# A change to a kernel

A Trainium2 kernel in Tile. Each change is traced through the code before it is run; then its result is given, and at the end why.

## The inputs

From the reference program:

~~~python
D_MODEL = 1024
BATCH = 1
SEQ = 256
DEPTH = 2
D_MIX = D_MODEL
CONV_DIM = D_MIX // 4
CONV_K = 3
MLA_HEADS = 8
MLA_NOPE = 64
MLA_ROPE = 32
MLA_V = 64
MLA_Q_RANK = 384
MLA_KV_RANK = 256
LRU_DIM = D_MIX // 4
LRU_BLOCKS = 4
LRU_BW = LRU_DIM // LRU_BLOCKS
LRU_CONV_K = 4
LRU_C = 8.0
ROPE_THETA = 10000.0
Q_BLOCK = 128
D_FF = 3584
N_EXPERTS = 8
TOP_K = 2
N_DENSE = (DEPTH + 1) // 2
N_MOE = DEPTH // 2
DN_ALPHA = (2.0 * DEPTH) ** 0.25
DN_BETA = (8.0 * DEPTH) ** -0.25
LN_EPS = 1e-5
RMS_EPS = 1e-6
IN_SPLITS = (CONV_DIM, CONV_DIM, CONV_DIM, MLA_Q_RANK, MLA_KV_RANK, MLA_ROPE, LRU_DIM, LRU_DIM)
D_IN = sum(IN_SPLITS)
MIX_SPLITS = (CONV_DIM, MLA_HEADS * MLA_V, LRU_DIM)
kernel_name = "hymba_style_conv_mla_rglru_moe_encoder"
~~~

The reference program's inputs, by name, type and shape:

~~~text
x: float32 [1, 256, 1024]
ln_in_g: float32 [1024]
ln_in_b: float32 [1024]
w_in: float32 [2, 1024, 1952]
conv_w: float32 [2, 3, 256]
q_norm_g: float32 [2, 384]
w_uq: float32 [2, 384, 768]
kv_norm_g: float32 [2, 256]
w_ukv: float32 [2, 256, 1024]
lru_conv_w: float32 [2, 4, 256]
lru_conv_b: float32 [2, 256]
lru_wa: float32 [2, 2, 4, 64, 64]
lru_ba: float32 [2, 2, 256]
lru_wi: float32 [2, 2, 4, 64, 64]
lru_bi: float32 [2, 2, 256]
lru_lam: float32 [2, 2, 256]
mix_norm_g: float32 [2, 1024]
w_out: float32 [2, 1024, 1024]
ln1_g: float32 [2, 1024]
ln1_b: float32 [2, 1024]
dense_w_gate: float32 [1, 1024, 3584]
dense_w_up: float32 [1, 1024, 3584]
dense_w_down: float32 [1, 3584, 1024]
moe_w_router: float32 [1, 1024, 8]
moe_w_gate: float32 [1, 8, 1024, 3584]
moe_w_up: float32 [1, 8, 1024, 3584]
moe_w_down: float32 [1, 8, 3584, 1024]
ln2_g: float32 [2, 1024]
ln2_b: float32 [2, 1024]
~~~

## The kernel

This version passes the check below. Parts that the changes do not touch are left out, as marked.

~~~python
from contextlib import ExitStack
import numpy as np
import concourse.bass as bass
import concourse.tile as tile
from concourse import mybir
from concourse._compat import with_exitstack
from concourse.masks import make_identity
F32 = mybir.dt.float32
F32R = mybir.dt.float32r
I32 = mybir.dt.int32
AF = mybir.ActivationFunctionType
OP = mybir.AluOpType
AX = mybir.AxisListType
P = 128
D = 1024
S = 256
NB = S // P
DC = D // P
HEADS = 8
EXPERTS = 8
FB = 7
ALPHA = 4.0 ** 0.25
LN_EPS = 1e-5
RMS_EPS = 1e-6
TILE = 2048
PIECE = 1024
PP_CONVW, PP_QG, PP_KVG, PP_LCW, PP_LCB = 0, 6, 9, 11, 19
HI_POOL = (1, 3, 5, 6, 7, 8, 10)
LO_POOL = (5,)
HI_POOL_MOE = ()
MIX_KINDS = [PIECE] * 4 + [0] + [PIECE] * 6 + [768] + [PIECE] * 2 + [768] + [PIECE] * 2 + [768] + [PIECE] * 2 + [768] + [PIECE] * 10
PP_BA, PP_BI, PP_LAM, PP_MG, PP_L = 21, 25, 29, 33, 41
PP_ROUTER = 2 * PP_L
PP_N = PP_ROUTER + DC * EXPERTS
RING = 7
PIECES = 5
class Pair:
    def __init__(self, hi, lo):
        self.hi, self.lo = hi, lo
    def __getitem__(self, key):
        return Pair(self.hi[key], self.lo[key] if self.lo is not None else None)
@with_exitstack
def hybrid_encoder_kernel(ctx, tc, x_in, pp_in, lnr_in, tab_in, wa_in, wm_in, out):
    nc = tc.nc
    V, A, G, T = nc.vector, nc.scalar, nc.gpsimd, nc.tensor
    consts = ctx.enter_context(tc.tile_pool(name="consts", bufs=1))
    ring = ctx.enter_context(tc.tile_pool(name="ring", bufs=RING))
    pieces = ctx.enter_context(tc.tile_pool(name="pieces", bufs=PIECES))
    state = ctx.enter_context(tc.tile_pool(name="state", bufs=1))
    small = ctx.enter_context(tc.tile_pool(name="small", bufs=4))
    psum = ctx.enter_context(tc.tile_pool(name="psum", bufs=8, space=bass.MemoryType.PSUM))
    def mm(dst, lhsT, rhs, start, stop):
        if isinstance(lhsT, Pair):
            terms = [(lhsT.hi, rhs.hi)]
            if rhs.lo is not None:
                terms.append((lhsT.hi, rhs.lo))
            if lhsT.lo is not None:
                terms.append((lhsT.lo, rhs.hi))
        else:
            terms = [(lhsT, rhs)]
        for i, (a, b) in enumerate(terms):
            T.matmul(dst, lhsT=a, rhs=b, start=start and i == 0,
                     stop=stop and i == len(terms) - 1, skip_group_check=True)
    def bank(name):
        return psum.tile([P, 512], F32, name=name, tag="bank")
    stream = [(wa_in, i) for i in range(wa_in.shape[0])] + [(wm_in, i) for i in range(wm_in.shape[0])]
    cursor = [0, None]
    ready = []
    hi_pool = {m + i for m in (0, 31 + 12 * FB) for i in HI_POOL}
    moe_first = 62 + 12 * FB
    lo_pool = {moe_first + 12 * b + i for b in range(EXPERTS * FB) for i in LO_POOL}
    hi_pool |= {moe_first + 12 * b + i for b in range(EXPERTS * FB) for i in HI_POOL_MOE}
    kinds = MIX_KINDS + [PIECE] * (12 * FB) + MIX_KINDS
    spare = {}
    def fresh():
        return ring.tile([P, TILE], F32, name="w", tag="w")
    def load_piece():
        i, k = divmod(cursor[0], TILE // PIECE)
        if k == 0:
            src, j = stream[i]
            cursor[1] = spare.pop(i, fresh)()
            nc.sync.dma_start(out=cursor[1], in_=src[j])
        cursor[0] += 1
        return cursor[1][:, k * PIECE:(k + 1) * PIECE]
    def ahead(n, low=None):
        while len(ready) < n and cursor[0] < 2 * len(stream):
            k = cursor[0]
            kind = kinds[k] if k < len(kinds) else PIECE
            src = load_piece()
            if kind == 0:
                ready.append(src)
                continue
            hi = pieces.tile([P, PIECE], F32R, name="hi", tag="hi")
            lo = pieces.tile([P, PIECE], F32R, name="lo", tag="lo")
            if k in hi_pool:
                G.tensor_scalar(hi[:, :kind], src[:, :kind], 1.0, 0.0, op0=OP.mult, op1=OP.add)
            else:
                A.copy(hi[:, :kind], src[:, :kind])
            w = Pair(hi, lo)
            w.todo = (lo[:, :kind], src[:, :kind], hi[:, :kind].bitcast(F32))
            if k in lo_pool:
                G.tensor_tensor(*w.todo, op=OP.subtract)
                w.todo = None
            ready.append(w)
        for w in ready[:n if low is None else low]:
            todo = getattr(w, "todo", None)
            if todo is not None:
                V.tensor_tensor(*todo, op=OP.subtract)
                w.todo = None
    def take(look=PIECES - 1):
        ahead(max(1, len(ready)), 1)
        w = ready.pop(0)
        ahead(look, max(0, look - 1))
        return w
    xs = []
    for b in range(NB):
        t = state.tile([P, D], F32, name=f"x{b}")
        nc.sync.dma_start(out=t, in_=x_in[b * P:(b + 1) * P, :])
        xs.append(t)
    lnp = ctx.enter_context(tc.tile_pool(name="lnp", bufs=1))
    rows = {}
    def load_rows(i, eng=nc.gpsimd):
        t = lnp.tile([P, 2 * D], F32, name="lnrows", tag="lnrows")
        for j in range(2):
            rows[i, j] = t[:, j * D:(j + 1) * D]
            eng.dma_start(out=rows[i, j], in_=lnr_in[2 * i + j:2 * i + j + 1, :].to_broadcast([P, D]))
    load_rows(0, nc.sync)
    pp = consts.tile([P, PP_N], F32, name="pp")
    nc.sync.dma_start(out=pp, in_=pp_in)
    tab = consts.tile([P, 2 * S + P], F32, name="tab")
    ident = consts.tile([P, P], F32, name="ident")
    make_identity(nc, ident)
    ones = consts.tile([P, P], F32, name="ones")
    G.memset(ones, 1.0)
    mhalf = consts.tile([P, 1], F32, name="mhalf")
    G.memset(mhalf, -0.5)
    stat = {}
    def half_stats(b, h):
        if h == 0:
            stat[b] = small.tile([P, 2, 6], F32, name="stats", tag="stats")
        V.bn_stats(stat[b][:, h, :], xs[b][:, h * 512:(h + 1) * 512])
    def scale_stats(b):
        mv = small.tile([P, 2], F32, name="mv", tag="mv")
        V.bn_aggr(mv, stat[b])
        ve = small.tile([P, 1], F32, name="ve", tag="ve")
        V.tensor_scalar_add(ve, mv[:, 1:2], LN_EPS)
        rstd = small.tile([P, 1], F32, name="rstd", tag="rstd")
        G.tensor_tensor(rstd, ve, mhalf, op=OP.pow)
        nmu = small.tile([P, 1], F32, name="nmu", tag="nmu")
        V.tensor_scalar_mul(nmu, mv[:, 0:1], -1.0)
        stat[b] = (mv, rstd, nmu)
    def centre(b, h, i):
        x = xs[b][:, h * 512:(h + 1) * 512]
        V.scalar_tensor_tensor(x, x, stat[b][0][:, 0:1], rows[i, 0][:, h * 512:(h + 1) * 512],
                               op0=OP.subtract, op1=OP.mult)
    def shift(b, h, i):
        x = xs[b][:, h * 512:(h + 1) * 512]
        V.scalar_tensor_tensor(x, x, stat[b][1], rows[i, 1][:, h * 512:(h + 1) * 512],
                               op0=OP.mult, op1=OP.add)
    def layer_norm(b, i):
        for h in range(2):
            half_stats(b, h)
        scale_stats(b)
        for h in range(2):
            centre(b, h, i)
            shift(b, h, i)
    def boundary(i, final=None, router=False):
        def stats(b):
            for h in range(2):
                if final is not None:
                    final(b, h)
                half_stats(b, h)
            scale_stats(b)
        if router:
            xf = state.tile([P, DC, S], F32, name="xT_f", tag="xT_hi")
            plg = bank("plg")
        else:
            hi = state.tile([P, DC, S], F32R, name="xT_hi", tag="xT_hi")
            lo = state.tile([P, DC, S], F32R, name="xT_lo", tag="xT_lo")
        banks = []
        def turn(b, q):
            if b == 0:
                banks.append(bank("xTp"))
            for k in range(2):
                T.transpose(banks[q][:, k * S + b * P:k * S + (b + 1) * P],
                            xs[b][:, (2 * q + k) * P:(2 * q + k + 1) * P], ident)
        def route(b):
            sl = slice(b * P, (b + 1) * P)
            for q in range(4):
                src = banks[q].rearrange("p (c t) -> p c t", c=2)[:, :, sl]
                if q % 2 == 0 or b == 0:
                    A.copy(xf[:, 2 * q:2 * q + 2, sl], src)
                else:
                    V.tensor_copy(xf[:, 2 * q:2 * q + 2, sl], src)
            for c in range(DC):
                w = pp[:, PP_ROUTER + c * EXPERTS:PP_ROUTER + (c + 1) * EXPERTS]
                T.matmul(plg[0:EXPERTS, sl], lhsT=w, rhs=xf[:, c, sl], start=b == 0 and c == 0,
                         stop=c == DC - 1, skip_group_check=True)
        def views(b, q):
            sl = slice(b * P, (b + 1) * P)
            return (banks[q].rearrange("p (c t) -> p c t", c=2)[:, :, sl],
                    hi[:, 2 * q:2 * q + 2, sl], lo[:, 2 * q:2 * q + 2, sl])
        def keep(q):
            src, dh, dl = views(1, q)
            A.copy(dh, src)
            V.tensor_tensor(dl, src, dh.bitcast(F32), op=OP.subtract)
        stats(0)
        if final is None:
            stats(1)
        x = xs[0][:, 512:]
        A.activation(x, x, AF.Identity, bias=stat[0][2])
        A.activation(x, x, AF.Copy, scale=stat[0][1])
        G.tensor_tensor(x, x, rows[i, 0][:, 512:], op=OP.mult)
        G.tensor_tensor(x, x, rows[i, 1][:, 512:], op=OP.add)
        centre(0, 0, i)
        shift(0, 0, i)
        if final is not None:
            stats(1)
        for q in range(4):
            turn(0, q)
            if router:
                continue
            src, dh, dl = views(0, q)
            y = state.tile([P, 2, P], F32, name="xTb", tag="xTb", bufs=4)
            A.copy(y, src)
            A.copy(dh, src)
            G.tensor_tensor(dl, y, dh.bitcast(F32), op=OP.subtract)
        if router:
            route(0)
        elif final is not None:
            ahead(2, 1)
        centre(1, 0, i)
        shift(1, 0, i)
        centre(1, 1, i)
        shift(1, 1, i)
        for q in range(4):
            turn(1, q)
        if router:
            route(1)
            return plg
        for q in range(4):
            keep(q)
        ahead(PIECES - 1, 2)
        return Pair(hi, lo)
    cdec = consts.tile([P, 8], F32, name="cdec")
    hbias = consts.tile([P, 2, 8], F32, name="hbias")
    def decay_consts():
        lam = consts.tile([P, 8], F32, name="lam")
        for l in range(2):
            o = l * PP_L
            V.tensor_scalar_mul(hbias[:, l, :], pp[:, o + PP_BA:o + PP_BA + 8], 0.5)
            V.tensor_scalar_mul(lam[:, 4 * l:4 * l + 4], pp[:, o + PP_LAM:o + PP_LAM + 4], -1.0)
        na = consts.tile([P, 8], F32, name="nabs")
        V.tensor_scalar_mul(na, lam, -1.0)
        V.tensor_tensor(na, na, lam, op=OP.min)
        base = consts.tile([P, 1], F32, name="ebase")
        V.memset(base, float(np.e))
        t = consts.tile([P, 8], F32, name="texp")
        G.tensor_tensor(t, base.to_broadcast([P, 8]), na, op=OP.pow)
        s = consts.tile([P, 8], F32, name="sat")
        V.tensor_scalar_add(s, t, 2.0)
        V.reciprocal(s, s)
        V.tensor_tensor(s, s, t, op=OP.mult)
        z = consts.tile([P, 8], F32, name="zat")
        V.tensor_tensor(z, s, s, op=OP.mult)
        acc = consts.tile([P, 8], F32, name="accat")
# ... lines 267 to 269 left out
        V.scalar_tensor_tensor(acc, acc, 1.0, s, op0=OP.add, op1=OP.mult)
        V.tensor_scalar(lam, lam, 0.0, 2.0, op0=OP.max, op1=OP.mult)
        V.scalar_tensor_tensor(cdec, acc, 4.0, lam, op0=OP.mult, op1=OP.add)
    def rms_scale(sqs, n, name):
        pb = bank("rms_" + name)
        for b in range(NB):
            for i, s in enumerate(sqs):
                T.matmul(pb[:, b * P:(b + 1) * P], lhsT=s[:, b * P:(b + 1) * P], rhs=ones,
                         start=b == 0 and i == 0, stop=i == len(sqs) - 1, skip_group_check=True)
        ve = small.tile([P, NB], F32, name="rve", tag="rve")
        V.tensor_scalar(ve, pb[:, 0:NB * P:P], 1.0 / n, RMS_EPS, op0=OP.mult, op1=OP.add)
        rstd = small.tile([P, NB], F32, name="rrs_" + name, tag="rrs_" + name, bufs=1)
        G.tensor_tensor(rstd, ve, mhalf.to_broadcast([P, NB]), op=OP.pow)
        return rstd
    def bcast_cols(rstd, name):
        pb = bank("bc_" + name)
        for b in range(NB):
            T.matmul(pb[:, b * P:(b + 1) * P], lhsT=rstd[:, b:b + 1].to_broadcast([P, P]), rhs=ident,
                     start=b == 0, stop=True, skip_group_check=True)
        return pb[:, 0:S]
    def mixer(l, xT):
        o = l * PP_L
        def col(i):
            return pp[:, o + i:o + i + 1]
        with tc.tile_pool(name=f"mix{l}", bufs=1) as mx:
            def tmp(name, shape=(P, 512), tag="t", bufs=8):
                return mx.tile(list(shape), F32, name=name, tag=tag, bufs=bufs)
            def half(name):
                t = mx.tile([P, 2, S], F32R, name=name, tag="half", bufs=8)
                return Pair(t[:, 0, :], t[:, 1, :])
            later = []
            def tick(n=1):
                for _ in range(n):
                    if later:
                        later.pop(0)()
            def zgroup(dst, m=P, start=True):
                w = take()
                for c in range(DC):
                    mm(dst, w[:, c * P:c * P + m], xT[:, c, :], start and c == 0, c == DC - 1)
            def scaled_pair(name, src, g, squares):
                pr = half(name)
                A.activation(pr.hi, src, AF.Copy, scale=g)
                s = tmp(name + "sq", (P, S), tag="sq", bufs=5)
                A.activation(s, src, AF.Square)
                squares.append(s)
                V.scalar_tensor_tensor(pr.lo, src, g, pr.hi.bitcast(F32), op0=OP.mult, op1=OP.subtract)
                return pr
            lxp = tmp("lxp", (P, 2, S + 3), tag="lxp", bufs=1)
# ... lines 318 to 321 left out
            for i in range(2):
                zgroup(pz[:, i * S:(i + 1) * S], start=i == 0)
            A.copy(lxp[:, :, 1:S + 1], pz.rearrange("p (c t) -> p c t", c=2))
            if l == 0:
                decay_consts()
# ... lines 327 to 333 left out
            def zq(i):
                pz = bank("zq")
                zgroup(pz[:, 0:S])
                cq.append(scaled_pair(f"cq{i}", pz[:, 0:S], col(PP_QG + i), qsq))
            def zkv(i):
                pz = bank("zkv")
                zgroup(pz[:, 0:S])
                raw = tmp(f"ckvraw{i}", (P, S), tag="q", bufs=4)
                A.copy(raw, pz[:, 0:S])
                s = tmp("ckvsq", (P, S), tag="sq", bufs=5)
                A.activation(s, pz[:, 0:S], AF.Square)
                kvsq.append(s)
                kvraw.append(raw)
            kvraw = []
            def norm_kv(i, rb):
                y = kvraw[i]
                V.scalar_tensor_tensor(y, y, col(PP_KVG + i), rb, op0=OP.mult, op1=OP.mult)
                pr = half("ckv")
                A.copy(pr.hi, y)
                V.tensor_tensor(pr.lo, y, pr.hi.bitcast(F32), op=OP.subtract)
                ckv.append(pr)
            ss, us, rs = [], [], []
            def gates(d, wgate):
                th = []
                for kind in range(2):
                    pg = bank("pg")
                    for i in range(2):
                        g0 = ((d * 2 + kind) * 2 + i) * P
                        T.matmul(pg[:, i * S:(i + 1) * S], lhsT=wgate[:, g0:g0 + P], rhs=xc[:, i * S:(i + 1) * S],
                                 start=i == 0, stop=True, skip_group_check=True)
                    t = tmp(f"th{kind}")
                    for i in range(2):
                        A.activation(t[:, i * S:(i + 1) * S], pg[:, i * S:(i + 1) * S], AF.Tanh,
                                     scale=0.5, bias=hbias[:, l, kind * 4 + d * 2 + i:kind * 4 + d * 2 + i + 1])
                    th.append(t)
                s = th[0]
                for i in range(2):
# ... lines 371 to 374 left out
                V.tensor_scalar_max(s, s, 1e-30)
                ss.append(s)
                us.append(th[1])
                rs.append(r)
            hsum = []
            def queue_recurrence():
                def inv(d, i):
                    sl = slice(i * S, (i + 1) * S)
                    V.reciprocal(rs[d][:, sl], rs[d][:, sl])
                def gate_input(d):
                    s, u, r = ss[d], us[d], rs[d]
                    V.scalar_tensor_tensor(u, u, 1.0, xc, op0=OP.add, op1=OP.mult)
                    G.tensor_tensor(s, s, r, op=OP.mult)
                    G.tensor_tensor(u, u, s, op=OP.mult)
                    G.tensor_scalar(r, r, 2.0, -1.0, op0=OP.mult, op1=OP.add)
                def scan(d):
                    u, r, h = us[d], rs[d], ss[d]
                    for i in range(2):
                        sl = slice(i * S, (i + 1) * S)
                        if d == 0:
                            V.tensor_tensor_scan(h[:, sl], r[:, sl], u[:, sl], 0.0, op0=OP.mult, op1=OP.add)
                        else:
                            V.tensor_tensor_scan(h[:, sl][:, ::-1], r[:, sl][:, ::-1], u[:, sl][:, ::-1], 0.0,
                                                 op0=OP.mult, op1=OP.add)
                def total():
                    G.tensor_tensor(ss[0], ss[0], ss[1], op=OP.add)
                    hsum.append(ss[0])
                for d in range(2):
                    for i in range(2):
                        later.append(lambda d=d, i=i: inv(d, i))
                    later.append(lambda d=d: gate_input(d))
                later.append(lambda: scan(0))
                later.append(lambda: scan(1))
                later.append(total)
            gl = {}
            zb = [None]
            def filler(i, between=None):
# ... lines 412 to 417 left out
                if i == 1:
                    gl["cc"] = tmp("cc")
                    A.copy(gl["cc"], pz)
                elif i == 3:
                    up = tmp("up", (P, 2, S + 2), tag="up", bufs=1)
# ... lines 423 to 427 left out
                    def taps(c):
                        d = yc[:, c * S:(c + 1) * S]
                        V.tensor_scalar(d, up[:, c, 0:S], col(PP_CONVW + c), None, op0=OP.mult)
                        for j in range(1, 3):
                            V.scalar_tensor_tensor(d, up[:, c, j:j + S], col(PP_CONVW + 2 * j + c), d,
                                                   op0=OP.mult, op1=OP.add)
                    later[:0] = [lambda: taps(0), lambda: taps(1)]
                elif i == 7:
                    gl["cb"] = tmp("cb")
                    A.copy(gl["cb"], pz)
                    G.tensor_tensor(gl["yc"], gl["yc"], gl["cb"], op=OP.mult)
                elif i == 5:
# ... lines 440 to 467 left out
            def make_q(h0):
                w = take()
                res = []
                for h in (h0, h0 + 1):
                    pq = bank("pq")
                    for c in range(3):
                        k = (h % 2) * 3 + c
                        mm(pq[:, 0:S], w[:, k * P:(k + 1) * P], cq[c], c == 0, c == 2)
                    res.append((h, pq))
                return res
            def keep_q(res):
                for h, pq in res:
                    q = tmp("q", (P, S), tag="q", bufs=4)
                    V.tensor_tensor(q, pq[:, 0:S], tq, op=OP.mult)
                    qs[h] = q
# ... lines 483 to 491 left out
            kt = mx.tile([P, HEADS, S], F32, name="kt")
            pk = bank("krot")
            T.matmul(pk[:, 0:S], lhsT=tab[0:64, 2 * S:2 * S + P], rhs=kr, start=True, stop=True)
            krow = tmp("krow", (P, S), tag="kr", bufs=1)
            A.copy(krow[64:128, :], pk[64:128, 0:S])
            G.tensor_scalar(kt[64:128, :, :], krow[64:128, None, :].to_broadcast([64, HEADS, S]), 1.0, 0.0,
                            op0=OP.mult, op1=OP.add)
# ... lines 499 to 503 left out
            vt = mx.tile([P, NB, 512], F32, name="vt")
            w = take()
            for b in range(NB):
                pv = bank("pv")
                for c in range(2):
                    mm(pv, ckv[c][:, b * P:(b + 1) * P], w[:, c * 512:(c + 1) * 512], c == 0, c == 1)
                A.copy(vt[:, b, :], pv)
            tick()
            w = take()
            for hp in range(4):
# ... lines 514 to 516 left out
                for k in range(2):
                    A.copy(kt[0:64, 2 * hp + k, :], pk[64 * k:64 * k + 64, 0:S])
            tick()
            gsq = {}
            def group_square(name, y):
                sq = tmp("ysq")
                A.activation(sq, y, AF.Square)
                gsq[name] = [sq[:, 0:S], sq[:, S:2 * S]]
            def group_norm(name, y, rstd, m0):
                rb = bcast_cols(rstd, name)
                prs = []
                for i in range(2):
                    yi = y[:, i * S:(i + 1) * S]
                    V.scalar_tensor_tensor(yi, yi, col(PP_MG + m0 + i), rb, op0=OP.mult, op1=OP.mult)
                    pr = half("yn")
                    A.copy(pr.hi, yi)
                    G.tensor_tensor(pr.lo, yi, pr.hi.bitcast(F32), op=OP.subtract)
                    prs.append(pr)
                return prs
            probs, pTs, sums = {}, {}, {}
            def scores(h):
                ps = bank("ps")
                for b in range(NB):
                    T.matmul(ps[:, b * S:(b + 1) * S], lhsT=qs[h][:, b * P:(b + 1) * P], rhs=kt[:, h, :],
                             start=b == 0, stop=True, skip_group_check=True)
                nm = small.tile([P, NB], F32, name="nm", tag="nm")
                V.tensor_reduce(nm, ps.rearrange("p (b k) -> p b k", b=NB), axis=AX.X, op=OP.max, negate=True)
                return ps, nm
            def softmax(h, ps, nm):
                pe = tmp("pe", tag="pe", bufs=2)
                sm = small.tile([P, NB], F32, name="sm", tag="sm")
                for b in range(NB):
                    A.activation(pe[:, b * S:(b + 1) * S], ps[:, b * S:(b + 1) * S], AF.Exp,
                                 bias=nm[:, b:b + 1], accum_out=sm[:, b:b + 1])
                probs[h], sums[h] = pe, sm
            def normalise(h):
                pe, sm = probs[h], sums[h]
                V.reciprocal(sm, sm)
                for b in range(NB):
                    V.tensor_scalar(pe[:, b * S:(b + 1) * S], pe[:, b * S:(b + 1) * S], sm[:, b:b + 1], None,
                                    op0=OP.mult)
            def flip(h):
                pe = probs.pop(h)
                pt = bank("pt")
                for j in range(NB):
                    for b in range(NB):
                        T.transpose(pt[:, j * S + b * P:j * S + (b + 1) * P],
                                    pe[:, b * S + j * P:b * S + (j + 1) * P], ident)
                pT = tmp("pT", tag="pT", bufs=2)
                A.copy(pT, pt)
                pTs[h] = pT
            yms, msq, po = [], [], [None]
            def values(h):
                k = h % 2
                if k == 0:
                    po[0] = bank("po")
                pT = pTs.pop(h)
                for j in range(NB):
                    T.matmul(po[0][64 * k:64 * k + 64, 0:S], lhsT=vt[:, j, h * 64:(h + 1) * 64],
                             rhs=pT[:, j * S:(j + 1) * S], start=j == 0, stop=j == NB - 1,
                             skip_group_check=True)
                if k == 1:
                    yms.append(scaled_pair("ym", po[0][:, 0:S], col(PP_MG + 2 + h // 2), msq))
            acc = None
            def project(i, pr):
                w = take()
                for b in range(NB):
                    for h in range(2):
                        mm(acc[b][h], pr[:, b * P:(b + 1) * P], w[:, h * 512:(h + 1) * 512], i == 0, i == 3)
# ... lines 586 to 622 left out
            project(3, ync[1])
            for b in range(NB):
                for h in range(2):
                    sl = slice(h * 512, (h + 1) * 512)
                    V.scalar_tensor_tensor(xs[b][:, sl], xs[b][:, sl], ALPHA, acc[b][h], op0=OP.mult, op1=OP.add)
            rm = rms_scale(msq, 512, "m")
            ws = [take(4 - i) for i in range(4)]
            ahead(1, 1)
            def final(b, h):
                pa = bank(f"accm{b}{h}")
                for i in range(4):
                    mm(pa, yms[i][:, b * P:(b + 1) * P], ws[i][:, h * 512:(h + 1) * 512], i == 0, i == 3)
                x = xs[b][:, h * 512:(h + 1) * 512]
                V.scalar_tensor_tensor(x, pa, rm[:, b:b + 1], x, op0=OP.mult, op1=OP.add)
            return boundary(1 + 2 * l, final, router=l == 1)
    def dense(xT):
        with tc.tile_pool(name="ffn", bufs=2) as fp:
            acc = [[bank(f"dacc{b}{h}") for h in range(2)] for b in range(NB)]
            hs, ds = {}, {}
            count = FB * 4
            tail = count - 4
            def down(n, b, k):
                mm(acc[b][k], hs[n][:, b * P:(b + 1) * P], ds[n][:, k * 512:(k + 1) * 512],
                   n == 0, n == count - 1)
            for n in range(count):
                pgu = bank("gu")
                for k in range(2):
                    w = take()
                    for c in range(DC):
                        mm(pgu[:, k * S:(k + 1) * S], w[:, c * P:(c + 1) * P], xT[:, c, :],
                           k == 0 and c == 0, c == DC - 1)
                h = fp.tile([P, S], F32, name="h", tag="h", bufs=3)
                A.activation(h, pgu[:, 0:S], AF.Silu)
                V.tensor_tensor(h, h, pgu[:, S:2 * S], op=OP.mult)
                hp = fp.tile([P, 2, S], F32R, name="hp", tag="hp", bufs=6)
                A.copy(hp[:, 0, :], h)
                G.tensor_tensor(hp[:, 1, :], h, hp[:, 0, :].bitcast(F32), op=OP.subtract)
                hs[n] = Pair(hp[:, 0, :], hp[:, 1, :])
                if 0 < n <= tail:
                    ds[n - 1] = take()
                    for b in range(NB):
                        for k in range(2):
                            down(n - 1, b, k)
                if n == 2:
                    load_rows(2)
            for n in range(tail, count):
                ds[n] = take(count - n)
            ahead(1, 1)
            def final(b, h):
                for n in range(tail, count):
                    down(n, b, h)
                x = xs[b][:, h * 512:(h + 1) * 512]
                V.scalar_tensor_tensor(x, x, ALPHA, acc[b][h], op0=OP.mult, op1=OP.add)
            return boundary(2, final)
    def moe(plg):
        with tc.tile_pool(name="moe", bufs=2) as mp:
            xh, xl = [], []
            for b in range(NB):
                h = mp.tile([P, D], F32R, name=f"xh{b}", bufs=1)
                A.copy(h, xs[b])
                lo = mp.tile([P, D], F32R, name=f"xl{b}", bufs=1)
                xh.append(h)
                xl.append(lo)
            V.tensor_tensor(xl[1], xs[1], xh[1].bitcast(F32), op=OP.subtract)
            G.tensor_tensor(xl[0], xs[0], xh[0].bitcast(F32), op=OP.subtract)
            lowm = mp.tile([P, 8, 8], F32, name="lowm", bufs=1)
            G.affine_select(lowm, ones[:, 0:64].rearrange("p (a b) -> p a b", a=8), pattern=[[1, 8], [-1, 8]],
                            base=0, channel_multiplier=0, compare_op=OP.is_gt, fill=0.0)
            tri = mp.tile([P, P], F32, name="tri", bufs=1)
            G.affine_select(tri, ones, pattern=[[1, P]], base=0, channel_multiplier=-1,
                            compare_op=OP.is_gt, fill=0.0)
            iota = mp.tile([P, P], F32, name="iota", bufs=1)
            G.iota(iota, pattern=[[1, P]], base=0, channel_multiplier=0, allow_small_or_imprecise_dtypes=True)
            base = mp.tile([P, 1], F32, name="base", bufs=1)
            G.memset(base, float(np.e))
            lgT = mp.tile([EXPERTS, S], F32, name="lgT", bufs=1)
            V.tensor_copy(lgT, plg[0:EXPERTS, 0:S])
            ahead(PIECES - 1, 1)
            pl = bank("pl")
            for b in range(NB):
                T.transpose(pl[:, b * 8:(b + 1) * 8], lgT[:, b * P:(b + 1) * P], ident[0:8, 0:8])
            L = mp.tile([P, NB, 8], F32, name="L", bufs=1)
            V.tensor_copy(L, pl[:, 0:16].rearrange("p (b e) -> p b e", b=NB))
            sel = mp.tile([P, NB, 8], F32, name="sel", bufs=1)
            comb = mp.tile([P, NB, 8], F32, name="comb", bufs=1)
            posm = mp.tile([P, NB, 8], F32, name="posm", bufs=1)
            me = L[:, :, :, None].to_broadcast([P, NB, 8, 8])
            ot = L[:, :, None, :].to_broadcast([P, NB, 8, 8])
            gt = mp.tile([P, NB, 8, 8], F32, name="gt", bufs=1)
            V.tensor_tensor(gt, ot, me, op=OP.is_gt)
            eq = mp.tile([P, NB, 8, 8], F32, name="eq", bufs=1)
            V.tensor_tensor(eq, ot, me, op=OP.is_equal)
            V.tensor_tensor(eq, eq, lowm[:, None].to_broadcast([P, NB, 8, 8]), op=OP.mult)
            V.tensor_tensor(gt, gt, eq, op=OP.add)
            rank = mp.tile([P, NB, 8], F32, name="rank", bufs=1)
            V.tensor_reduce(rank, gt, axis=AX.X, op=OP.add)
            V.tensor_scalar(sel, rank, 1.5, None, op0=OP.is_lt)
            pc = bank("pc")
            T.matmul(pc[:, 0:16], lhsT=tri, rhs=sel.rearrange("p b e -> p (b e)"), start=True, stop=False,
                     skip_group_check=True)
            T.matmul(pc[:, 8:16], lhsT=ones, rhs=sel[:, 0, :], start=False, stop=True, skip_group_check=True)
            V.tensor_scalar(posm, sel, -1000.0, 1000.0, op0=OP.mult, op1=OP.add)
            ahead(PIECES - 1, 2)
            V.tensor_tensor(posm, posm, pc[:, 0:16].rearrange("p (b e) -> p b e", b=NB), op=OP.add)
            def onehots(e0, slots):
                ohp = mp.tile([P, NB, 2, P], F32R, name="ohp", tag="ohp", bufs=2)
                for b in range(NB):
                    V.tensor_tensor(ohp[:, b], slots[:, None, :].to_broadcast([P, 2, P]),
                                    posm[:, b, e0:e0 + 2, None].to_broadcast([P, 2, P]), op=OP.is_equal)
                return ohp
            def gather(ohp):
                xg = [mp.tile([P, 2, DC, P], F32R, name="xg", tag="xg", bufs=3) for _ in range(2)]
                for q in range(4):
                    pb = bank("pxg")
                    for k in range(2):
                        c = 2 * q + k
                        for b in range(NB):
                            rhs = ohp[:, b].rearrange("p e s -> p (e s)")
                            for i, xx in enumerate((xh, xl)):
                                T.matmul(pb[:, k * S:(k + 1) * S], lhsT=xx[b][:, c * P:(c + 1) * P], rhs=rhs,
                                         start=k == 0 and b == 0 and i == 0, stop=b == NB - 1 and i == 1,
                                         skip_group_check=True)
                    pv = pb.rearrange("p (c e s) -> p c e s", c=2, e=2)
                    for k in range(2):
                        dh = xg[k][:, 0, 2 * q:2 * q + 2]
                        A.copy(dh, pv[:, :, k])
                        V.tensor_tensor(xg[k][:, 1, 2 * q:2 * q + 2], pv[:, :, k], dh.bitcast(F32), op=OP.subtract)
                return [Pair(xg[k][:, 0], xg[k][:, 1]) for k in range(2)]
            def scatter_lhs(ohp, k, e):
                pt = bank("poh")
                for b in range(NB):
                    T.transpose(pt[:, b * P:(b + 1) * P], ohp[:, b, k, :].bitcast(F32), ident)
                pg = bank("pgs")
                for b in range(NB):
                    T.matmul(pg[:, 0:1], lhsT=ohp[:, b, k, :].bitcast(F32), rhs=comb[:, b, e:e + 1],
                             start=b == 0, stop=b == NB - 1)
                ohT = state.tile([P, 2, P], F32R, name="ohT", tag="xTb", bufs=4).rearrange("p b s -> p (b s)")
                A.copy(ohT, pt[:, 0:S])
                gs = small.tile([P, 1], F32, name="gs", tag="gs", bufs=4)
                V.tensor_copy(gs, pg[:, 0:1])
                return ohT, gs
            oh0 = onehots(0, iota)
            ahead(PIECES - 1, 3)
            xg0 = gather(oh0)
            for b in range(NB):
                G.tensor_scalar(xs[b], xs[b], ALPHA, 0.0, op0=OP.mult, op1=OP.add)
            nm = mp.tile([P, NB], F32, name="rnm", bufs=1)
            V.tensor_reduce(nm, L, axis=AX.X, op=OP.max, negate=True)
            sh = mp.tile([P, NB, 8], F32, name="sh", bufs=1)
            V.tensor_tensor(sh, L, nm[:, :, None].to_broadcast([P, NB, 8]), op=OP.add)
            V.tensor_scalar_max(sh, sh, -80.0)
            G.tensor_tensor(sh, base[:, :, None].to_broadcast([P, NB, 8]), sh, op=OP.pow)
            V.tensor_tensor(sh, sh, sel, op=OP.mult)
            sm = mp.tile([P, NB], F32, name="rsm", bufs=1)
            V.tensor_reduce(sm, sh, axis=AX.X, op=OP.add)
            V.reciprocal(sm, sm)
            V.tensor_tensor(comb, sh, sm[:, :, None].to_broadcast([P, NB, 8]), op=OP.mult)
            pn = bank("pn")
            for b in range(NB):
                T.matmul(pn[:, 0:8], lhsT=ones, rhs=sel[:, b, :], start=b == 0, stop=b == NB - 1)
            cmax = mp.tile([P, 1], F32, name="cmax", bufs=1)
            V.tensor_reduce(cmax, pn[:, 0:8], axis=AX.X, op=OP.max)
            flag = mp.tile([P, 1], I32, name="flag", bufs=1)
            V.tensor_copy(flag, cmax)
            def turn(h):
                pt = bank("pht")
                for j in range(4):
                    T.transpose(pt[:, j * P:(j + 1) * P], h[:, j * P:(j + 1) * P], ident)
                hT = mp.tile([P, 2, 512], F32R, name="hT", tag="hT", bufs=2)
                A.copy(hT[:, 0, :], pt)
                V.tensor_tensor(hT[:, 1, :], pt, hT[:, 0, :].bitcast(F32), op=OP.subtract)
                return Pair(hT[:, 0, :], hT[:, 1, :])
            def down(hp, py, first, last):
                for j in range(4):
                    w = take()
                    for k in range(2):
                        mm(py[k], hp[:, j * P:(j + 1) * P], w[:, k * 512:(k + 1) * 512],
                           first and j == 0, last and j == 3)
            def scatter(ohT, gs, py):
                y = state.tile([P, 2, D], F32R, name="y", tag="xT_hi")
                for k in range(2):
                    sl = slice(k * 512, (k + 1) * 512)
                    A.activation(y[:, 0, sl], py[k], AF.Copy, scale=gs)
                    V.scalar_tensor_tensor(y[:, 1, sl], py[k], gs, y[:, 0, sl].bitcast(F32),
                                           op0=OP.mult, op1=OP.subtract)
                def add(b, k):
                    sl = slice(k * 512, (k + 1) * 512)
                    pb = bank("psc")
                    for i in range(2):
                        T.matmul(pb, lhsT=ohT[:, b * P:(b + 1) * P], rhs=y[:, i, sl], start=i == 0, stop=i == 1)
                    V.tensor_tensor(xs[b][:, sl], xs[b][:, sl], pb, op=OP.add)
                return [lambda b=b, k=k: add(b, k) for b in range(NB) for k in range(2)]
            def experts(slots, oh, xg):
                xgs, ohs, last, py = {0: xg[0], 1: xg[1]}, {0: oh}, None, None
                left = []
                def finish(hp, e, fb, py):
                    down(hp, py, fb == 0, fb == FB - 1)
                    if fb == FB - 1:
                        left.extend(scatter(*scatter_lhs(ohs[e // 2], e % 2, e), py))
                for e in range(EXPERTS):
                    for fb in range(FB):
                        pgu = []
                        hp = None
                        for i in range(2):
                            pb = bank("gu")
                            for q in range(4):
                                w = take()
                                for k in range(2):
                                    c = 2 * q + k
                                    mm(pb, xgs[e][:, c, :], w[:, k * 512:(k + 1) * 512], c == 0, c == DC - 1)
                                if left:
                                    left.pop(0)()
                                if i == 1 and q == 0 and last is not None:
                                    hp = turn(last[0])
                            pgu.append(pb)
                        h = mp.tile([P, 512], F32, name="h", tag="h", bufs=2)
                        A.activation(h, pgu[0], AF.Silu)
                        V.tensor_tensor(h, h, pgu[1], op=OP.mult)
                        if last is not None:
                            finish(hp, *last[1:])
                        if fb == 3 and e % 2 == 1 and e + 1 < EXPERTS:
                            ohs[e // 2 + 1] = onehots(e + 1, slots)
                            xgs[e + 1], xgs[e + 2] = gather(ohs[e // 2 + 1])
                        if fb == 0:
                            py = [bank(f"py{k}") for k in range(2)]
                        last = (h, e, fb, py)
                finish(turn(last[0]), *last[1:])
                for f in left:
                    f()
            first = moe_first // 2 + RING
            spare.update({first + i: f for i, f in enumerate((
                lambda: state.tile([P, TILE], F32, name="w", tag="xT_lo"),
                lambda: mp.tile([P, TILE], F32, name="w", tag="wx", bufs=1),
                lambda: mp.tile([P, TILE], F32, name="w", tag="xg", bufs=3),
                lambda: lnp.tile([P, TILE], F32, name="w", tag="lnrows"),
                lambda: state.tile([P, TILE], F32, name="w", tag="xT_hi")))})
            experts(iota, oh0, xg0)
            ordered.close()
            load_rows(4)
            cnt = nc.values_load(flag[0:1, 0:1], min_val=0, max_val=S,
                                 skip_runtime_bounds_check_because="at most every token is counted")
            with tc.If(cnt > P):
                stream.extend((wm_in, i) for i in range(wm_in.shape[0]))
                iota2 = mp.tile([P, P], F32, name="iota2", bufs=1)
                V.tensor_scalar_add(iota2, iota, float(P))
                oh = onehots(0, iota2)
                experts(iota2, oh, gather(oh))
            for b in range(NB):
                layer_norm(b, 4)
                nc.sync.dma_start(out=out[b * P:(b + 1) * P, :], in_=xs[b])
    nc.sync.dma_start(out=tab, in_=tab_in)
    ordered = ExitStack()
# ... lines 875 to 877 left out
    xT = dense(xT)
    plg = mixer(1, xT)
    moe(plg)
def _moe_order():
    order, late = [], []
    for e in range(EXPERTS):
        for b in range(FB):
            order += [(e, b, i, q) for i in range(2) for q in range(4)]
            order += late
            late = [(e, b, 2, q) for q in range(4)]
    return order + late
def _pack(x, ln_in_g, ln_in_b, w_in, conv_w, q_norm_g, w_uq, kv_norm_g, w_ukv, lru_conv_w, lru_conv_b,
# ... lines 890 to 892 left out
    def cols(v):
        return np.asarray(v).reshape(-1, P).T
    pp = []
    for l in range(2):
        pp += [cols(conv_w[l]), cols(q_norm_g[l]), cols(kv_norm_g[l]), cols(lru_conv_w[l]), cols(lru_conv_b[l]),
               cols(lru_ba[l]), cols(lru_bi[l]), cols(lru_lam[l]), cols(mix_norm_g[l])]
    pp.append(np.asarray(moe_w_router)[0].reshape(DC, P, EXPERTS).transpose(1, 0, 2).reshape(P, -1))
    pp = np.concatenate(pp, axis=1)
    lnr = np.stack([ln_in_g, ln_in_b, ln1_g[0], ln1_b[0], ln2_g[0], ln2_b[0],
# ... lines 902 to 915 left out
    def swapped(a):
        return np.concatenate([a[..., 16:32], a[..., 0:16]], axis=-1)
    def stationary(w):
        n = w.shape[1] // P
        return w.reshape(DC, P, n, P).transpose(2, 1, 0, 3).reshape(n, P, PIECE)
    def moving(w):
        return w.reshape(-1, P, D)
    def tiles(ps):
        a = np.stack(ps)
        return a.reshape(-1, 2, P, PIECE).transpose(0, 2, 1, 3).reshape(-1, P, TILE)
    def pad(a):
        return np.concatenate([a, np.zeros((P, PIECE - a.shape[1]), f)], axis=1)
# ... lines 928 to 956 left out
    wa = tiles(mixer_pieces(0) + ffn + mixer_pieces(1))
    wm = np.empty((EXPERTS * FB * 12, P, PIECE), f)
    order = _moe_order()
    where = {k: i for i, k in enumerate(order)}
    for i, w in enumerate((moe_w_gate, moe_w_up)):
        w = np.asarray(w)[0].reshape(EXPERTS, 4, 2, P, FB, 512)
        for e in range(EXPERTS):
            for b in range(FB):
                for q in range(4):
                    wm[where[e, b, i, q]].reshape(P, 2, 512)[...] = w[e, q, :, :, b].transpose(1, 0, 2)
    w = np.asarray(moe_w_down)[0].reshape(EXPERTS, FB, 4, P, D)
    for e in range(EXPERTS):
        for b in range(FB):
            for q in range(4):
# ... lines 971 to 974 left out
def kernel(**inputs):
# ... lines 976 to 980 left out
    for name, a in _pack(**{k: np.asarray(v) for k, v in inputs.items()}).items():
        a = np.ascontiguousarray(a)
        arrays[f"in_{name}_dram"] = a
        args.append(nc.dram_tensor(f"in_{name}_dram", a.shape, mybir.dt.from_np(a.dtype), kind="ExternalInput").ap())
    args.append(nc.dram_tensor("out_0_dram", (1, S, D), F32, kind="ExternalOutput").ap()[0])
# ... lines 986 to 990 left out
~~~

## The check

Each version is built for the chip and then run in the instruction-level simulator with its race detector on. The run must end, and the outputs must be finite and agree with the reference within bounds. A version can fail by a data race, a semaphore race, a deadlock, NaN or inf, wrong values, a read of memory that it has not written, or a refusal by the build. The simulator fills memory that was never written with NaN and refuses most reads of bytes that still belong to an earlier tile. Tile gives a tile its slot at its first write; tiles of one tag take their slots in the order in which the code first writes them, while other ready work may be reordered; a deadlock over slots is found when the kernel is built. The race detector takes semaphore waits and drains, with what follows from them, as order. Queue order serves between TensorE's matmuls and transposes, except in the row-tile case below; on another engine it does not order a compute instruction's write after an earlier compute instruction's read, whatever the distance. It also counts as data races, when nothing orders them, two engines on one PSUM bank and 32-partition quadrant, reads included; two matmuls from different row tiles of one tiling mode into one bank and quadrant; and two Pool instructions in which different Q7 cores both read or both write the same 16 partitions, the cores being counted from each operand's start partition. A wait on an engine's compute instruction covers its earlier compute instructions. Most reads of SBUF or PSUM bytes last written under another tensor's name are refused, padding included.

## Change 1, to the kernel above

~~~diff
--- before.py
+++ after.py
@@ -32,8 +32,8 @@
 PP_BA, PP_BI, PP_LAM, PP_MG, PP_L = 21, 25, 29, 33, 41
 PP_ROUTER = 2 * PP_L
 PP_N = PP_ROUTER + DC * EXPERTS
-RING = 7
-PIECES = 5
+RING = 9
+PIECES = 3
 class Pair:
     def __init__(self, hi, lo):
         self.hi, self.lo = hi, lo
~~~

### Trace

1. The diff has one hunk with two constants. `RING = 7` becomes 9: `bufs` of pool `ring` (tag `w`), and the stream index `first = moe_first // 2 + RING`. `PIECES = 5` becomes 3: `bufs` of pool `pieces` (tags `hi` and `lo`), the default `look=PIECES - 1`, and the `ahead(PIECES - 1, ...)` calls in `boundary` and `moe`.

2. Space. A `w` tile is 2048 x 4 = 8192 bytes per partition, so the ring grows from 57344 to 73728, which is +16384. A `hi` plus `lo` pair is 8192 bytes, so pieces shrink from 40960 to 24576, which is -16384. The net is exactly zero, so there is no refusal for space.

3. Does the moved `first` put a spare tile in a bad place? `moe_first` = 62 + 84 = 146 and 146 // 2 = 73, so `first` goes from 80 to 82, and the spares serve indices 82 to 86. When `spare.update` runs, the cursor stands only a few pieces past 146, near index 74, so none is skipped. Index 86 holds MoE pieces 26 and 27, in block fb=2. The `y` tile on tag `xT_hi` is first written after fb=6. The third `xg` slot is taken at index 84, before the gather at e=1, fb=3. The `lnrows` spare comes before `load_rows(4)`. All five are 8 KiB, like their tags, and the order of writers is kept.

4. The ordinary path with three slots: `take()` pops one piece and `ahead(2, 1)` brings `ready` to two, so one in use plus two ready makes three. In `zgroup`, the `dense` gate/up loop, `project` and the expert loops, the popped piece is read at once, so its slot comes free for the next `hi`. First, middle and last trips all stay at three.

5. Does the early `lo` write by Pool upset slot order? For k in `lo_pool`, `G.tensor_tensor(*w.todo...)` writes the newer `lo` before the older one. With w0 in use, b newer and a older, the order is w0, b, a: three tiles, whose predecessors have finished their reads. No cycle arises here.

6. Are all low halves written before they are read? `take` begins with `ahead(max(1, len(ready)), 1)`, which drains the todo of `ready[0]` before `ready.pop(0)`. Smaller lookahead leaves that line intact, so no unwritten `lo` is read.

7. The explicit counts do not use PIECES. In `mixer`: `ws = [take(4 - i) for i in range(4)]`. Before it, `ready` holds 2. With i=0, ws0 is popped and `ahead(4, 3)` builds pieces until four are ready: ws1, ws2, ws3 and n4. That is five pieces with no reader yet written in the code. Trips i=1, 2, 3 ask for 3, 2, 1 and add nothing. Five slots held exactly these; three do not.

8. Who frees ws0? Only `final`: `mm(pa, yms[i]..., ws[i]...)` for i=0..3, for each of four (b, h). The last reader of ws0 is in `final(1, 1)`. The write `A.copy(hi[:, :kind], src[:, :kind])` of ws3 needs ws0's slot. In code order `final(0, 0)` already reads ws3 at i=3, ahead of the ws0 reads in `final(0, 1)`, `final(1, 0)` and `final(1, 1)`. Followed as written, the ws3 copy waits for `final(1, 1)`, and `final(1, 1)` stands behind `final(0, 0)`, which waits for ws3.

9. Could reordering open the cycle? The i=0 matmuls of the four `accm` banks need only `yms[0]`, ws0 and a free bank, so a scheduler free to hoist them could release ws0, and likewise ws1 by the i=1 matmuls. That freedom is doubtful: `ordered = ExitStack()` is set up before the layers and `ordered.close()` comes only after `experts(iota, oh0, xg0)`. Lines 875 to 877, which fill it, are left out. Its name, span and the hand-placed lookahead point to issue in code order over both mixers and `dense`. This cannot be settled from the printed lines.

10. `dense` has the same shape: `ds[n] = take(count - n)` for n = 24 to 27 asks for 4, 3, 2, 1, and `final` reads all four for (0, 0) before ds[24] is last read for (1, 1). It is a second occurrence, met later.

11. Races: the pools track slots by tile, and no added instruction or altered engine appears. The fault found is over slots, not unordered accesses or values.

12. Weighing: space, spare tiles and low halves close. The four-piece hold against three slots is first met in mixer 0, on tag `hi` at the fourth piece. In code order it is a certain cycle that the build should find. Only free hoisting of later TensorE matmuls would save it. The forecast is a deadlock.

Verdict before the run: it deadlocks (chance of passing: 17 in 100).

### Result

The version deadlocked.

~~~text
DeadlockException: Deadlock detected!
Tile hi_1367 (needed by I-1369, InstTensorCopy from kernel.py::98) is waiting for a slot of tag 'hi' (without tag= or offset=, a tile's tag is its name) of pool 'pieces' (bufs=3); all of that tag's slots are held by hi_1304, hi_1329, hi_1362.
Tile w_1949 (needed by I-1950, InstDMACopy from kernel.py::82) is waiting for a slot of tag 'w' (without tag= or offset=, a tile's tag is its name) of pool 'ring' (bufs=9); all of that tag's slots are held by w_1365, w_1491, w_1553, w_1618, w_1671, w_1735, w_1785, w_1838, w_1902.
If the tiles on a line above must be live at the same time, raise bufs= for their tag or give some of them another tag.
  line 986, in kernel: with _tile.TileContext(nc) as tc:
~~~

## Trying a fix

Steps 7, 8 and 10 hold: at `bufs=3`, `hi_1304`, `hi_1329` and `hi_1362` fit ws0 to ws2, and `hi_1367` fits ws3. `w_1949`, in the nine-slot ring, is likely only queued behind that. Both four-piece holds must go, so each piece is read when taken.

~~~diff
--- before.py
+++ after.py
@@ -627,12 +627,14 @@
                     V.scalar_tensor_tensor(xs[b][:, sl], xs[b][:, sl], ALPHA, acc[b][h], op0=OP.mult, op1=OP.add)
             rm = rms_scale(msq, 512, "m")
-            ws = [take(4 - i) for i in range(4)]
+            pas = [[bank(f"accm{b}{h}") for h in range(2)] for b in range(NB)]
+            for i in range(4):
+                w = take()
+                for b in range(NB):
+                    for h in range(2):
+                        mm(pas[b][h], yms[i][:, b * P:(b + 1) * P], w[:, h * 512:(h + 1) * 512], i == 0, i == 3)
             ahead(1, 1)
             def final(b, h):
-                pa = bank(f"accm{b}{h}")
-                for i in range(4):
-                    mm(pa, yms[i][:, b * P:(b + 1) * P], ws[i][:, h * 512:(h + 1) * 512], i == 0, i == 3)
                 x = xs[b][:, h * 512:(h + 1) * 512]
-                V.scalar_tensor_tensor(x, pa, rm[:, b:b + 1], x, op0=OP.mult, op1=OP.add)
+                V.scalar_tensor_tensor(x, pas[b][h], rm[:, b:b + 1], x, op0=OP.mult, op1=OP.add)
             return boundary(1 + 2 * l, final, router=l == 1)
     def dense(xT):
@@ -667,9 +669,10 @@
                     load_rows(2)
             for n in range(tail, count):
-                ds[n] = take(count - n)
+                ds[n] = take()
+                for b in range(NB):
+                    for k in range(2):
+                        down(n, b, k)
             ahead(1, 1)
             def final(b, h):
-                for n in range(tail, count):
-                    down(n, b, h)
                 x = xs[b][:, h * 512:(h + 1) * 512]
                 V.scalar_tensor_tensor(x, x, ALPHA, acc[b][h], op0=OP.mult, op1=OP.add)
~~~

Each piece is now read before the next `take`, so one in use and two ready fill three slots, in both the mixer and `dense`. Each bank keeps its order of sums. Four `accm` banks are live together, but the `acc` banks are read earlier in the code, so eight suffice. Space is unchanged. The remaining risk is a hold or lookahead in a left-out line, or a later slot fault over the moved spare tiles. Chance of passing: 86 in 100.

The patched version passed the check.

The pass confirms that three slots serve both mixers and `dense` once each tail piece is read when taken, with eight banks sufficing; the patched version was not run on a chip. The patch cures the fault and keeps both constants. It gives up the four-piece lookahead and the second token block's tail matmuls placed after the first block's `stats(0)`. The `dense` hunk was not tested alone, so its need is not proven.

## Why change 1 failed

The message and the check give the rule: a tile needs a free slot of its tag at its first write, and a slot comes free only after its tile's last use. Where the newest tile is read before the last read of each older tile in a hold, and those reads keep that order, every tile in that hold needs its own slot. Before the change, `PIECES = 5` gave the five live pieces of `take(4 - i)` one slot each.

On a chip. The build stops while the instructions are being ordered, so no program exists and nothing reaches a chip.

The trace in hindsight. Steps 7 and 8 decided it, and the message bears them out. Step 9 rested on a guess about `ordered`, whose lines are left out; the result settles that no reordering released ws0 in this build, but not what `ordered` does. Step 4 covers only printed takes; the patched version's pass shows that no left-out one deadlocks at three slots, not how many tiles it holds. Step 10's second occurrence in `dense` was mended in the same patch and was not run on its own. The same `ws` line in mixer 1 was not named separately; the one edit in `mixer` serves both layers. The pass of the patched version, which keeps both constants, supports the space total and the moved spare tiles.

To carry over. When a pool's `bufs` is lowered, look for every place that keeps several of its tiles for later reads, whatever the lookahead depth, as the list `ws` and `ds[n] = take(count - n)` did. Count the tiles live at once there, and check whether the first reader of the newest comes before the last readers of all the older ones.
